# A change to a kernel

A Trainium2 kernel in Tile for eight cores. Each change is traced through the code before it is run; then its result is given, and at the end why.

## The inputs

From the reference program:

~~~python
D_MODEL = 2048
BATCH = 1
SEQ = 256
DEPTH = 2
HEAD_DIM = 128
BRANCH_HEADS = 4
BRANCH_WIDTH = BRANCH_HEADS * HEAD_DIM
N_BRANCH = 4
A_KV_HEADS = 2
A_HALF_WINDOW = 128
B_WIN_ROWS = 8
B_WIN_COLS = 16
C_PATTERNS = ((128, 1), (512, 4), (2048, 16))
C_GROUPS = len(C_PATTERNS)
C_KV_HEADS = BRANCH_HEADS
D_KV_HEADS = 2
GRID_W = 64
ROPE_THETA = 10000.0
Q_BLOCK = 128
NORM_EPS = 1e-6
F32 = jnp.float32
IN_SPLITS = (
    BRANCH_WIDTH, A_KV_HEADS * HEAD_DIM, A_KV_HEADS * HEAD_DIM, BRANCH_WIDTH,
    BRANCH_WIDTH, BRANCH_WIDTH, BRANCH_WIDTH, BRANCH_WIDTH,
    C_GROUPS * BRANCH_WIDTH, C_KV_HEADS * HEAD_DIM, C_KV_HEADS * HEAD_DIM, BRANCH_WIDTH,
    BRANCH_WIDTH, D_KV_HEADS * HEAD_DIM, D_KV_HEADS * HEAD_DIM, BRANCH_WIDTH,
    N_BRANCH * D_MODEL,
)
IN_WIDTH = sum(IN_SPLITS)
IN_OFFSETS = tuple(int(o) for o in np.cumsum(IN_SPLITS)[:-1])
kernel_name = 'hybrid_gated_four_mixer_encoder'
_drawn_inputs = setup_float32
def setup_float32(seed: int = 0) -> dict:
    key = jax.random.key(0)
    ks = jax.random.split(key, 11)
    nrm = jax.random.normal
    return {
        'x': nrm(ks[0], (BATCH, SEQ, D_MODEL), F32),
        'norm_g': 1.0 + 0.02 * nrm(ks[1], (DEPTH, D_MODEL), F32),
        'w_in': nrm(ks[2], (DEPTH, D_MODEL, IN_WIDTH), F32) * D_MODEL ** -0.5,
        'gate_b': 0.1 * nrm(ks[3], (DEPTH, N_BRANCH, D_MODEL), F32),
        'a_sink': 0.5 * nrm(ks[4], (DEPTH, BRANCH_HEADS), F32),
        'b_rpb': 0.1 * nrm(ks[5], (DEPTH, BRANCH_HEADS, 2 * B_WIN_ROWS - 1, 2 * B_WIN_COLS - 1), F32),
        'd_q_norm': 1.0 + 0.02 * nrm(ks[6], (DEPTH, HEAD_DIM), F32),
        'd_k_norm': 1.0 + 0.02 * nrm(ks[7], (DEPTH, HEAD_DIM), F32),
        'w_branch': nrm(ks[8], (DEPTH, N_BRANCH, BRANCH_WIDTH, D_MODEL), F32) * BRANCH_WIDTH ** -0.5,
        'w_out': nrm(ks[9], (DEPTH, D_MODEL, D_MODEL), F32) * D_MODEL ** -0.5,
        'final_norm_g': 1.0 + 0.02 * nrm(ks[10], (D_MODEL,), F32),
    }
def setup_float32(seed=0):
    import zlib
    import numpy as np
    out = dict(_drawn_inputs(seed))
    spreads = {}
    factors = {'norm_g': 8.0,
     'gate_b': 8.0,
     'a_sink': 8.0,
     'b_rpb': 6.749,
     'd_q_norm': 8.0,
     'd_k_norm': 8.0,
     'final_norm_g': 2.865}
    for name, (base, spread) in spreads.items():
        noise = np.random.default_rng([zlib.crc32(name.encode()), seed]).standard_normal(out[name].shape)
        drawn = base * np.exp(spread * noise) if base else spread * noise
        out[name] = __import__('jax').numpy.asarray(drawn.astype(out[name].dtype))
    for name, factor in factors.items():
        out[name] = (out[name] * factor).astype(out[name].dtype)
    return out
def setup_inputs():
    return {k: jnp.asarray(v).astype(jnp.bfloat16) for k, v in setup_float32(0).items()}
~~~

## The kernel

This version passes the check below. Parts that the changes do not touch are left out, as marked.

~~~python
import ml_dtypes
import numpy as np
import concourse.bass as bass
import concourse.tile as tile
from concourse import mybir
BF = mybir.dt.bfloat16
F16 = mybir.dt.float16
F32 = mybir.dt.float32
AF = mybir.ActivationFunctionType
ALU = mybir.AluOpType
AX = mybir.AxisListType
GROUP = [list(range(8))]
# ... lines 13 to 23 left out
def _tables():
# ... lines 25 to 51 left out
    col = t % 64
# ... lines 53 to 79 left out
def kernel(tc, ins, outs):
    nc = tc.nc
    x, w_in = ins["x"], ins["w_in"]
    V, S, P, T, Q = nc.vector, nc.scalar, nc.gpsimd, nc.tensor, nc.sync
    S.preload_act_table_set("natural_log_exp_and_others")
    tab_np, mask_np = _tables()
    tab_d = nc.inline_tensor(tab_np, name="ktab")
    eye_d = nc.inline_tensor(np.eye(128).astype(ml_dtypes.bfloat16), name="keye")
    mask_d = nc.inline_tensor(mask_np, name="kmask")
    pid = Q.snap(Q.partition_id())
    t128 = Q.snap((pid % 4) * 128)
    is2 = Q.snap(pid // 4)
    not2 = Q.snap(1 - is2)
    p128 = Q.snap((pid % 2) * 128)
    dd = Q.snap((pid // 6) * 6656)
    own = Q.snap(pid * 256)
    ctb = Q.snap(t128 + 3584)
    def pick(c_off, t2_off):
        return Q.snap(c_off * not2 + t2_off * is2)
    import contextlib
    with contextlib.ExitStack() as st:
        cst = st.enter_context(tc.sbuf_pool(name="cst", bufs=1))
        wpl = st.enter_context(tc.sbuf_pool(name="wpl", bufs=1))
        wk = st.enter_context(tc.sbuf_pool(name="wk", bufs=2))
        psp = st.enter_context(tc.psum_pool(name="psp", bufs=4))
        psa = st.enter_context(tc.psum_pool(name="psa", bufs=4))
        def pj(shape=(128, 256), dt=F32, name="pj"):
            t = psp.tile([128, 512], dt, name=name, tag="pj")
# ... lines 108 to 124 stand in the diff
        def pace(d):
            for other in ([loads[-2]] if len(loads) >= 2 else []) + ([gate_on[0]] if gate_on[0] is not None else []):
                tc.add_manual_dep(d.ins, other.ins.name,
# ... lines 128 to 153 stand in the diff
        offs["q1"] = pick(ctb + 512, dd + p128 * 2 + 128)
        offs["q2"] = pick(ctb + 1024, t128 + 1536)
# ... lines 156 to 163 stand in the diff
            wb = wpl.tile([128, 16, 256], BF, name=f"wb{l}", tag="wp", bufs=7)
            wbv = ins["w_branch"][l].rearrange("n (m p) d -> p (n m) d", p=128)
            for e in range(2):
                pace(Q.dma_start(out=wb[:, e * 8:e * 8 + 8], in_=wbv[:, e * 8:e * 8 + 8]))
# ... lines 168 to 184 stand in the diff
        for c in range(4):
            for half in range(2):
                xt = pa([128, 2, 256], BF, name="xt")
                for kk in range(2):
                    k = c * 4 + half * 2 + kk
                    for b in range(2):
# ... lines 191 to 205 stand in the diff
        V.tensor_copy(out=idh[:], in_=idf)
        idr = cst.tile([128, 128], BF, name="idr")
        V.tensor_copy(out=idr[:], in_=tab[:, 1416:1544])
        perm16 = cst.tile([128, 2, 128], F16, name="perm16")
        V.tensor_copy(out=perm16[:], in_=tab[:, 0:256].rearrange("p (a q) -> p a q", a=2))
        id5 = cst.tile([128, 128], F32, name="id5")
        P.tensor_scalar(id5[:], idf, 1.0 / 32, None, ALU.mult)
        col = lambda c: tab[:, 1408 + c:1409 + c]
        gbh = cst.tile([128, 16], F32, name="gbh")
# ... lines 215 to 223 stand in the diff
        bias = []
        for l in range(2):
            br = cst.tile([128, 2, 4, 64], BF, name=f"br{l}")
            for r in range(4):
                src = bass.AP(rpb.tensor if hasattr(rpb, "tensor") else rpb,
                              Q.snap((pid % 4) * 465 + (l * 1860 + (7 - r) * 31 + 15 - 63)),
                              [[1, 64], [31, 4], [1, 64]])
                Q.dma_start(out=br[(r % 2) * 64:(r % 2) * 64 + 64, r // 2], in_=src)
            bias.append(br)
        skr = cst.tile([128, 2, 2], BF, name="skr")
        Q.dma_start(out=skr[:], in_=bass.AP(ins["a_sink"].tensor if hasattr(ins["a_sink"], "tensor") else ins["a_sink"],
                                            Q.snap((pid % 2) * 2), [[0, 128], [4, 2], [1, 2]]))
        xo = cst.tile([128, 2, 256], BF, name="xo")
# ... lines 237 to 244 stand in the diff
        for key in ("q0", "k0", "q1", "k1", "q2"):
            load_unit(1, key, offs[key])
        sink = []
        m2 = []
        gqs = []
        for l in range(2):
            sk = cst.tile([128, 3, 2], F32, name=f"sk{l}")
            V.memset(sk[:], NEG)
            for s in range(2):
                for b in range(2):
                    V.tensor_scalar(sk[:, s, b:b + 1], skr[:, l, s:s + 1], col(5), col(6), ALU.mult, ALU.add)
            nsk = cst.tile([128, 3, 2], F32, name=f"nsk{l}")
            V.tensor_scalar(nsk[:], sk[:], -1.0, None, ALU.mult)
            sink.append((sk, nsk))
            mb = cst.tile([128, 2, 256], BF, name=f"mb{l}")
            P.tensor_scalar(mb[:], bias[l][:].rearrange("p b j k -> p b (j k)"), col(7), None, ALU.mult)
            P.tensor_tensor(out=mb[:], in0=mb[:], in1=msk[:, 2], op=ALU.add)
            m2.append(mb)
            gq = cst.tile([128, 2], F32, name=f"gq{l}")
            for a, r in enumerate((34 + l, 36 + l)):
                V.tensor_scalar(gq[:, a:a + 1], vc[:, r:r + 1], col(3), col(4), ALU.mult, ALU.add)
            gp_ps = pa([128, 2], name="gp")
            T.matmul(gp_ps[:], lhsT=perm[0], rhs=gq[:], start=True, stop=True)
# ... lines 268 to 273 stand in the diff
            for a in range(2):
                P.tensor_scalar(tabs[:, 2 * a], tab[:, 256:512], gq[:, a:a + 1], None, ALU.mult)
                P.tensor_scalar(tabs[:, 2 * a + 1], tab[:, 512:768], gp[:, a:a + 1], None, ALU.mult)
            return tabs
        tq = {0: rope_tables(0)}
        xoT = cst.tile([128, 2, 256], BF, name="xoT")
        xo_ps = pa([128, 2, 256], BF, name="xops")
        for eb in range(2):
# ... lines 282 to 287 stand in the diff
            dg = wk.tile([128, 2, 128], F32, name=f"dg{l}", tag="dg_", bufs=1)
            for b in range(2):
                V.tensor_scalar(dg[:, b], idf, ms[:, b:b + 1], None, ALU.mult)
            rp = pa([128, 256], name="rp")
            T.matmul(rp[:], lhsT=ones[:], rhs=dg[:].rearrange("p b q -> p (b q)"), start=True, stop=True)
            R = wk.tile([128, 256], F32, name=f"R{l}", tag="R_", bufs=1)
            S.activation(R[:], rp[:], AF.Ln)
            S.activation(R[:], R[:], AF.Exp, scale=-0.5)
            Ri = wk.tile([128, 256], F32, name=f"Ri{l}", tag="R2_", bufs=1)
            V.tensor_scalar(Ri[:], rp[:], col(1), None, ALU.mult)
            rc = wk.tile([128, 2], F32, name=f"rc{l}", tag="rc_", bufs=1)
            S.activation(rc[:], ms[:], AF.Ln)
# ... lines 300 to 314 stand in the diff
                if lo:
                    T.matmul(ps, lhsT=lw, rhs=hL(k), start=False, stop=(k == order[-1]))
            def unit(ps, w, c0, lo=False):
                for k in order:
                    mm(ps, w, c0, k, lo)
            def rope_a(ps, key, kind):
                U = wk.tile([128, 256], UD, name=f"U{key}", tag="U", bufs=3)
                S.activation(U[:], ps, AF.Copy)
                sq = None
                if kind < 2:
                    sq = wk.tile([128, 256], SD, name=f"sq{key}", tag="sq", bufs=2)
                    S.activation(sq[:], ps, AF.Square)
                return U, sq
            def rope_b(us, key, kind, scale):
                U, sq = us
                _, R, Ri = rstd()
                pp = pa([128, 512], name="pp")
                sel = 0 if kind < 2 else 1
                if kind < 2:
                    T.matmul(pp[:, 256:512], lhsT=one_[:], rhs=sq[:], start=True, stop=True)
                T.matmul(pp[:, 0:256], lhsT=perm[sel] if l == 0 else perm16[:, sel], rhs=U[:], start=True, stop=True)
                if kind < 2:
                    ct, sn = tq[l][:, 2 * kind], tq[l][:, 2 * kind + 1]
                    rf = wk.tile([128, 256], F32, name=f"rf{key}", tag="rf", bufs=2)
# ... lines 339 to 341 left out
                else:
                    ct, sn = tab[:, 768:1024], tab[:, 1024:1280]
                    rf = R
                t1 = wk.tile([128, 256], F32, name=f"t1{key}", tag="t1", bufs=2)
                t2 = wk.tile([128, 256], F32, name=f"t2{key}", tag="t2", bufs=2)
                P.tensor_tensor(out=t1[:], in0=U[:], in1=ct, op=ALU.mult)
                V.tensor_tensor(out=t2[:], in0=pp[:, 0:256], in1=sn, op=ALU.mult)
                V.tensor_tensor(out=t1[:], in0=t1[:], in1=t2[:], op=ALU.add)
                o = wk.tile([128, 256], QD, name=f"r{key}{l}", tag=f"r{key}", bufs=1)
                V.scalar_tensor_tensor(o[:], t1[:], scale, rf[:], ALU.mult, ALU.mult)
# ... lines 352 to 355 left out
            Pm = wk.tile([128, 3, 2, 256], F16, name=f"P{l}", tag="P", bufs=1)
            def scores(j, q, k):
                sp = pa([128, 2, 256], name="sp")
                mk = msk[:, j] if j < 2 else m2[l][:]
                for b in range(2):
                    T.matmul(sp[:, b], lhsT=q[:, b * 128:(b + 1) * 128], rhs=k[:], start=True, stop=False)
                    T.matmul(sp[:, b], lhsT=(idb if j < 2 else idr)[:], rhs=mk[:, b], start=False, stop=True)
                V.tensor_reduce(nm[:, j], sp[:], AX.X, ALU.max, negate=True)
                V.tensor_tensor(out=nm[:, j], in0=nm[:, j], in1=nsk[:, j], op=ALU.min)
                for b in range(2):
                    S.activation(Pm[:, j, b], sp[:, b], AF.Exp, bias=nm[:, j, b:b + 1], accum_out=ls[:, j, b:b + 1])
            def new():
# ... lines 368 to 376 stand in the diff
                unit(pq1[:], W[l, "q1"], 0, lo)
                rq0 = rope_b(uq0, "q0", 0, SCALE)
                rk0 = rope_b(uk0, "k0", 1, 1.0)
                pk1 = new()
                uq1 = rope_a(pq1[:], "q1", 0)
                unit(pk1[:], W[l, "k1"], 0, lo)
# ... lines 383 to 396 stand in the diff
                uq1 = rope_a(pq1[:], "q1", 0)
            rq1 = rope_b(uq1, "q1", 0, SCALE)
            uk1 = rope_a(pk1[:], "k1", 2)
            pq2 = new()
            unit(pq2[:], W[l, "q2"], 0, lo)
            uq2 = rope_a(pq2[:], "q2", 2)
            scores(0, rq0, rk0)
            rk1 = rope_b(uk1, "k1", 2, 1.0)
            scores(1, rq1, rk0)
            vv = wk.tile([128, 2, 2, 128], F16, name=f"vv{l}", tag="vv", bufs=1)
            fv = wk.tile([128, 2, 2, 128], F16, name=f"fv{l}", tag="fv", bufs=1)
            rc, R, _ = rstd()
# ... lines 409 to 415 stand in the diff
                P.tensor_scalar(fv[:, b], vv[:, b], col(2), None, ALU.mult)
            scores(2, rq2, rk1)
            def silu(ps, shape, name):
                rb = R[:] if len(shape) == 2 else R[:].rearrange("p (o f) -> p o f", o=1).broadcast_to(shape)
                zr = wk.tile(shape, F32, name="zr" + name, tag="zr" + name, bufs=1)
                V.tensor_tensor(out=zr[:], in0=ps[:], in1=rb, op=ALU.mult)
                tz = wk.tile(shape, F32, name="tz" + name, tag="gr" if len(shape) == 3 else "gm", bufs=2)
                S.activation(tz[:], zr[:], AF.Exp, scale=-1.0)
                P.tensor_scalar(tz[:], tz[:], 2.0 ** 60, None, ALU.min)
                S.activation(tz[:], tz[:], AF.Ln, bias=1.0)
                S.activation(tz[:], tz[:], AF.Exp, scale=-1.0)
# ... lines 427 to 434 stand in the diff
            V.tensor_tensor(out=c1[:], in0=c1[:], in1=nm[:, 2], op=ALU.min)
            e1 = wk.tile([128, 3, 2], F32, name=f"e1{l}", bufs=1)
            es = wk.tile([128, 3, 2], F32, name=f"es{l}", bufs=1)
            V.tensor_tensor(out=nM[:], in0=c1[:].rearrange("p (o b) -> p o b", o=1).broadcast_to([128, 3, 2]), in1=nm[:], op=ALU.subtract)
            S.activation(e1[:], nM[:], AF.Exp, scale=col(2))
            V.tensor_tensor(out=es[:], in0=nm[:], in1=sk[:], op=ALU.add)
            S.activation(es[:], es[:], AF.Exp)
            tt = wk.tile([128, 3, 2], F32, name=f"tt{l}", bufs=1)
            V.tensor_tensor(out=tt[:], in0=e1[:], in1=ls[:], op=ALU.mult)
            ts = wk.tile([128, 2], F32, name=f"ts{l}", bufs=1)
            V.tensor_tensor(out=ts[:], in0=tt[:, 0], in1=tt[:, 1], op=ALU.add)
            V.tensor_tensor(out=ts[:], in0=ts[:], in1=tt[:, 2], op=ALU.add)
            LL = wk.tile([128, 3, 2], F32, name=f"LL{l}", bufs=1)
            V.tensor_tensor(out=LL[:], in0=ts[:].rearrange("p (o b) -> p o b", o=1).broadcast_to([128, 3, 2]), in1=tt[:], op=ALU.subtract)
            V.scalar_tensor_tensor(LL[:], LL[:], col(2), tt[:], ALU.mult, ALU.add)
            V.tensor_tensor(out=LL[:], in0=LL[:], in1=es[:], op=ALU.add)
            V.reciprocal(out=LL[:], in_=LL[:])
            V.tensor_tensor(out=LL[:], in0=LL[:], in1=e1[:], op=ALU.mult)
            Ds = []
            for j in range(3):
                D = wk.tile([128, 2, 128], F16, name=f"D{j}", tag=f"D{j}", bufs=1)
# ... lines 456 to 464 stand in the diff
                for kb in range(2):
                    for b in range(2):
                        T.matmul(pt[:, kb, b * 128:(b + 1) * 128], lhsT=Pm[:, j, b, kb * 128:(kb + 1) * 128], rhs=Ds[j][:, b], start=True, stop=True)
                s_ = wk.tile([128, 2, 256], F16, name=f"pts{j}", tag=f"pts{j}", bufs=1)
                if j == 1:
                    V.tensor_copy(out=s_[:], in_=pt[:])
# ... lines 471 to 496 stand in the diff
                terms = [(vv, 0, 0), (fv, 0, 1), (fv, 1, 2)] if j == 0 else ([(vv, 0, 1)] if j == 1 else [(vv, 1, 2)])
# ... lines 498 to 623 stand in the diff
            ev4h = ev4[b][:].bitcast(F16)
            ss2 = wk.tile([128, 1], F32, name="ss2", tag="ss2", bufs=2)
            rcf = wk.tile([128, 1], F32, name="rcf", tag="rcf", bufs=2)
            V.tensor_reduce(ss2[:], ev4[b][:, :, 128:129].rearrange("p r o -> p o r"), AX.X, ALU.add)
            V.tensor_scalar(rcf[:], ss2[:], 1.0 / (2048 * 256), EPS / 256, ALU.mult, ALU.add)
            S.activation(rcf[:], rcf[:], AF.Ln)
            S.activation(rcf[:], rcf[:], AF.Exp, scale=-0.5)
            V.tensor_scalar(ob[:, b, 0:1280].rearrange("p (r f) -> p r f", r=5), ev4h[:, 0:5, 0:256], rcf[:], None, ALU.mult)
            S.activation(ob[:, b, 1280:2048].rearrange("p (r f) -> p r f", r=3), ev4h[:, 5:8, 0:256], AF.Copy, scale=rcf[:])
            Q.dma_start(out=ov[:, b], in_=ob[:, b])
~~~

## The check

Each version is built for the chip and then run in the instruction-level simulator with its race detector on. The run must end, and the outputs must be finite and agree with the reference within bounds. A version can fail by a data race, a semaphore race, a deadlock, NaN or inf, wrong values, a read of memory that it has not written, or a refusal by the build. The simulator fills memory that was never written with NaN and refuses most reads of bytes that still belong to an earlier tile. Tile gives a tile its slot at its first write; tiles of one tag take their slots in the order in which the code first writes them, while other ready work may be reordered; a deadlock over slots is found when the kernel is built.

## Change 1, to the kernel above

~~~diff
--- before.py
+++ after.py
@@ -108,17 +108,25 @@
             return t[:, 0:256] if len(shape) == 2 else t[:].rearrange("p (a f) -> p a f", a=2)
         def pa(shape=(128, 512), dt=F32, name="pa"):
             return psa.tile(list(shape), dt, name=name, tag="pa")
+        idb = cst.tile([128, 128], BF, name="idb")
+        S.dma_start(out=idb[:], in_=eye_d[:, :])
+        vg = cst.tile([16, 128], BF, name="vg")
+        Q.dma_start(out=vg[:], in_=ins["norm_g"][0].rearrange("(k p) -> k p", p=128))
+        ones = cst.tile([128, 128], F32, name="ones")
+        onesb = cst.tile([128, 128], BF, name="onesb")
+        V.memset(onesb[:], 1.0)
+        V.memset(ones[:], 1.0)
+        warm = pa([128, 128], name="warm")
+        for i in range(40):
+            T.matmul(warm[:], lhsT=onesb[:], rhs=onesb[:], start=True, stop=True)
+        vr = cst.tile([40, 128], BF, name="vr")
         xs = cst.tile([128, 2, 2048], BF, name="xs", tag="big8")
         xv = x[0].rearrange("(b p) d -> p b d", p=128)
         for c in range(4):
             Q.dma_start(out=xs[:, :, c * 512:(c + 1) * 512], in_=xv[:, :, c * 512:(c + 1) * 512])
-        idb = cst.tile([128, 128], BF, name="idb")
-        S.dma_start(out=idb[:], in_=eye_d[:, :])
-        vr = cst.tile([40, 128], BF, name="vr")
-        S.dma_start(out=vr[0:16, :], in_=ins["norm_g"][0].rearrange("(k p) -> k p", p=128))
-        S.dma_start(out=vr[16:32, :], in_=ins["gate_b"][:, :, :].rearrange("l n (b p) -> (l n b) p", p=128))
-        S.dma_start(out=vr[34:36, :], in_=ins["d_q_norm"][:, :])
-        S.dma_start(out=vr[36:38, :], in_=ins["d_k_norm"][:, :])
+        S.dma_start(out=vr[0:16, :], in_=ins["gate_b"][:, :, :].rearrange("l n (b p) -> (l n b) p", p=128))
+        S.dma_start(out=vr[18:20, :], in_=ins["d_q_norm"][:, :])
+        S.dma_start(out=vr[20:22, :], in_=ins["d_k_norm"][:, :])
         W = {}
         loads = []
         gate_on = [None]
@@ -128,26 +136,30 @@
                                   mybir.DependencyInfo(mybir.DependencyClass.Sync, mybir.DependencyReason.DATA),
                                   reason="pace")
             loads.append(d)
-        def fetch(dst, src, e, paced):
-            d = Q.dma_start(out=dst, in_=src.rearrange("(r e p) c -> e p r c", e=2, p=128)[e])
+        def fetch(w, c, src, h, paced, by_k=False):
+            if by_k:
+                for e in range(2):
+                    Q.dma_start(out=w[:, e, 4 * h:4 * h + 4, c], in_=src.rearrange("(r e p) c -> e p r c", e=2, p=128)[e][:, 4 * h:4 * h + 4])
+                return
+            d = Q.dma_start(out=w[:, h, :, c], in_=src.rearrange("(r e p) c -> e p r c", e=2, p=128)[h])
             if paced:
                 pace(d)
         def load_unit(l, key, off, paced=True):
             w = wpl.tile([128, 2, 8, 128], BF, name=f"w{key}{l}", tag="wu", bufs=7)
             for e in range(2):
-                fetch(w[:, e], w_in[l, :, bass.ds(off, 128)], e, paced)
+                fetch(w, slice(0, 128), w_in[l, :, bass.ds(off, 128)], e, paced)
             W[l, key] = w
         def load_pair(l, key, off, paced=True):
             w = wpl.tile([128, 2, 8, 256], BF, name=f"w{key}{l}", tag="wp", bufs=7)
             for e in range(2):
-                fetch(w[:, e], w_in[l, :, bass.ds(off, 256)], e, paced)
+                fetch(w, slice(0, 256), w_in[l, :, bass.ds(off, 256)], e, paced)
             W[l, key] = w
-        def load_v(l, off0, off1, paced=True):
-            w = wpl.tile([128, 2, 8, 256], BF, name=f"wv{l}", tag="wp", bufs=7)
+        def load_two(l, key, off0, off1, paced=True):
+            w = wpl.tile([128, 2, 8, 256], BF, name=f"w{key}{l}", tag="wp", bufs=7)
             for i, o in enumerate((off0, off1)):
                 for e in range(2):
-                    fetch(w[:, e, :, i * 128:(i + 1) * 128], w_in[l, :, bass.ds(o, 128)], e, paced)
-            W[l, "v"] = w
+                    fetch(w, slice(i * 128, (i + 1) * 128), w_in[l, :, bass.ds(o, 128)], e, paced)
+            W[l, key] = w
         offs = {}
         offs["q0"] = pick(ctb, dd + p128 * 2)
         offs["k0"] = pick(ctb + 1536, dd + p128 + 512)
@@ -156,8 +168,8 @@
         offs["k1"] = pick(ctb + 1536, t128 + 2048)
         offs["v0"] = pick(ctb + 2048, dd + p128 + 768)
         offs["v1"] = pick(ctb + 2048, t128 + 2560)
-        offs["z01"] = pick(ctb + 2560, dd + p128 * 2 + 1024)
-        offs["z2"] = pick(ctb + 2560, t128 + 3072)
+        offs["z0"] = pick(ctb + 2560, dd + p128 * 2 + 1024)
+        offs["z1"] = pick(t128 + 3072, dd + p128 * 2 + 1152)
         for n in range(4):
             offs["g", n] = Q.snap(own + (8192 + n * 2048))
         def load_w_rest(l):
@@ -168,17 +180,22 @@
             W[l, "wb"] = wb
             wo = wpl.tile([128, 2, 8, 256], BF, name=f"wo{l}", tag="wp", bufs=7)
             for e in range(2):
-                fetch(wo[:, e], ins["w_out"][l], e, True)
+                fetch(wo, slice(0, 256), ins["w_out"][l], e, True)
             W[l, "wo"] = wo
-        Q.dma_start(out=vr[32:34, :], in_=ins["norm_g"][1, bass.ds(own, 256)].rearrange("(k p) -> k p", p=128))
-        load_unit(0, "q0", offs["q0"], False)
-        load_unit(0, "k0", offs["k0"], False)
+        for key in ("q0", "k0"):
+            W[0, key] = wpl.tile([128, 2, 8, 128], BF, name=f"w{key}0", tag="wu", bufs=7)
+        for h in range(2):
+            for key in ("q0", "k0"):
+                fetch(W[0, key], slice(0, 128), w_in[0, :, bass.ds(offs[key], 128)], h, False, by_k=True)
+        load_unit(0, "q1", offs["q1"], False)
+        Q.dma_start(out=vr[16:18, :], in_=ins["norm_g"][1, bass.ds(own, 256)].rearrange("(k p) -> k p", p=128))
         tab = cst.tile([128, 1544], F32, name="tab")
         Q.dma_start(out=tab[:], in_=tab_d[bass.ds(pid, 1)].rearrange("o p w -> (o p) w"))
-        vT = pa([128, 40], BF, name="vT")
-        T.transpose(vT[:, 0:38], vr[0:38, :], idb[0:38, 0:38])
         vc = cst.tile([128, 40], F32, name="vc")
-        V.tensor_copy(out=vc[:, 0:38], in_=vT[:, 0:38])
+        gT = pa([128, 16], BF, name="gT")
+        T.transpose(gT[:], vg[:], idb[0:16, 0:16])
+        g0c = cst.tile([128, 16], F32, name="g0c")
+        V.tensor_copy(out=g0c[:], in_=gT[:])
         hh = [cst.tile([128, 8, 256], F16, name=f"hh{i}", tag=f"hh{i}") for i in range(2)]
         hl = [cst.tile([128, 8, 256], F16, name=f"hl{i}", tag=f"hl{i}") for i in range(2)]
         ssq = cst.tile([128, 2], F32, name="ssq")
@@ -191,15 +208,17 @@
                         T.transpose(xt[:, kk, b * 128:(b + 1) * 128], xs[:, b, k * 128:(k + 1) * 128], idb[:])
                 for kk in range(2):
                     k = c * 4 + half * 2 + kk
-                    S.activation(hh[k // 8][:, k % 8], xt[:, kk], AF.Copy, scale=vc[:, k:k + 1])
-                    V.scalar_tensor_tensor(hl[k // 8][:, k % 8], xt[:, kk], vc[:, k:k + 1], hh[k // 8][:, k % 8], ALU.mult, ALU.subtract)
+                    last = S.activation(hh[k // 8][:, k % 8], xt[:, kk], AF.Copy, scale=g0c[:, k:k + 1])
+                    V.scalar_tensor_tensor(hl[k // 8][:, k % 8], xt[:, kk], g0c[:, k:k + 1], hh[k // 8][:, k % 8], ALU.mult, ALU.subtract)
         for b in range(2):
             jk = wk.tile([128, 2048], BF, name="jk", tag="ev20", bufs=1)
-            S.activation(jk[:], xs[:, b], AF.Square, accum_out=ssq[:, b:b + 1])
-        ones = cst.tile([128, 128], F32, name="ones")
-        V.memset(ones[:], 1.0)
-        onesb = cst.tile([128, 128], BF, name="onesb")
-        V.memset(onesb[:], 1.0)
+            sq_ = S.activation(jk[:], xs[:, b], AF.Square, accum_out=ssq[:, b:b + 1])
+            tc.add_manual_dep(sq_.ins, last.ins.name,
+                              mybir.DependencyInfo(mybir.DependencyClass.Sync, mybir.DependencyReason.DATA),
+                              reason="after x^T")
+        vT = pa([128, 40], BF, name="vT")
+        T.transpose(vT[:, 16:38], vr[0:22, :], idb[0:22, 0:22])
+        V.tensor_copy(out=vc[:, 16:38], in_=vT[:, 16:38])
         idf = tab[:, 1280:1408]
         perm = [tab[:, 0:128], tab[:, 128:256]]
         idh = cst.tile([128, 128], F16, name="idh")
@@ -215,9 +234,9 @@
         P.tensor_scalar(gbh[:], vc[:, 16:32], -1.0, None, ALU.mult)
         g1s = cst.tile([128, 2], F32, name="g1s")
         P.tensor_scalar(g1s[:], vc[:, 32:34], 1.0 / 16, None, ALU.mult)
-        for key in ("q1", "k1", "q2"):
+        for key in ("k1", "q2"):
             load_unit(0, key, offs[key], False)
-        load_v(0, offs["v0"], offs["v1"], False)
+        load_two(0, "v", offs["v0"], offs["v1"], False)
         msk = cst.tile([128, 3, 2, 256], BF, name="msk")
         Q.dma_start(out=msk[:], in_=mask_d[bass.ds(pid, 1)].rearrange("o p s b k -> (o p) s b k"))
         rpb = ins["b_rpb"]
@@ -237,8 +256,7 @@
         Q.dma_start(out=xo[:], in_=xv[:, :, bass.ds(own, 256)])
         gfb = cst.tile([128, 256], BF, name="gfb")
         Q.dma_start(out=gfb[:], in_=ins["final_norm_g"][:].rearrange("(o d) -> o d", o=1).broadcast_to([128, 256]))
-        load_pair(0, "z01", offs["z01"])
-        load_unit(0, "z2", offs["z2"])
+        load_two(0, "z", offs["z0"], offs["z1"])
         for n in range(4):
             load_pair(0, f"g{n}", offs["g", n])
         load_w_rest(0)
@@ -268,6 +286,10 @@
             gp = cst.tile([128, 2], F32, name=f"gpp{l}")
             V.tensor_copy(out=gp[:], in_=gp_ps[:])
             gqs.append((gq, gp))
+        nc32 = cst.tile([128, 1], F32, name="nc32")
+        V.tensor_scalar(nc32[:], col(7), 1.0 / 32, None, ALU.mult)
+        g2s = cst.tile([128, 2], F32, name="g2s")
+        V.tensor_scalar(g2s[:], vc[:, 32:34], 2.0, None, ALU.mult)
         def rope_tables(l):
             gq, gp = gqs[l]
             tabs = cst.tile([128, 4, 256], F32, name=f"rt{l}", tag="rt")
@@ -282,6 +304,9 @@
             for b in range(2):
                 T.transpose(xo_ps[:, eb, b * 128:(b + 1) * 128], xo[:, b, eb * 128:(eb + 1) * 128], idb[:])
         V.tensor_copy(out=xoT[:], in_=xo_ps[:])
+        xog = cst.tile([128, 2, 256], F32, name="xog", tag="jx")
+        for eb in range(2):
+            V.tensor_scalar(xog[:, eb], xoT[:, eb], g1s[:, eb:eb + 1], None, ALU.mult)
         def make_rstd(ss, scale, l):
             ms = wk.tile([128, 2], F32, name=f"ms{l}", tag="ms_", bufs=1)
             V.tensor_scalar(ms[:], ss, 1.0 / (2048 * scale), EPS / scale, ALU.mult, ALU.add)
@@ -300,15 +325,15 @@
             S.activation(rc[:], rc[:], AF.Exp, scale=-0.5)
             return rc, R, Ri
         def gather(cc, i, ev, send, pat):
-            inc = cc.remote_dma_broadcast_einops(ev[:], send[:], remote_sem=cc.sems[i], repeat=pat)
-            return lambda: cc.wait_inc(cc.sems[i], inc, acquire=[ev[:]])
-        def layer(l, hT, hL, rstd, xres):
+            inc = cc.remote_dma_broadcast_einops(ev, send, remote_sem=cc.sems[i], repeat=pat)
+            return lambda: cc.wait_inc(cc.sems[i], inc, acquire=[ev])
+        def layer(l, hT, hL, hB, rstd, xres):
             lo = hL is not None
             QD = F32 if l == 0 else F16
             UD = F32 if l == 0 else F16
             SD = F32 if l == 0 else BF
             one_ = ones if l == 0 else onesb
-            order = [0, 2, 4, 6, 8, 10, 12, 14, 1, 3, 5, 7, 9, 11, 13, 15] if l else list(range(16))
+            order = list(range(16))
             def mm(ps, w, c0, k, lo=False):
                 lw = w[:, k % 2, k // 2, c0:c0 + 128]
                 T.matmul(ps, lhsT=lw, rhs=hT(k), start=(k == order[0]), stop=(k == order[-1] and not lo))
@@ -368,9 +393,11 @@
                 return pj([128, 256], name="u")
             pq0, pk0 = new(), new()
             if l == 0:
-                for k in order:
-                    mm(pq0[:], W[l, "q0"], 0, k, lo)
-                    mm(pk0[:], W[l, "k0"], 0, k, lo)
+                for h in range(2):
+                    for src in (hT, hL):
+                        for ps, key in ((pq0, "q0"), (pk0, "k0")):
+                            for k in order[8 * h:8 * h + 8]:
+                                T.matmul(ps[:], lhsT=W[l, key][:, k % 2, k // 2], rhs=src(k), start=(k == 0 and src is hT), stop=(k == 15 and src is hL))
                 pq1 = new()
                 uq0 = rope_a(pq0[:], "q0", 0)
                 uk0 = rope_a(pk0[:], "k0", 1)
@@ -383,14 +410,12 @@
             else:
                 pq1, pk1 = new(), new()
                 four = [(pq0, "q0"), (pk0, "k0"), (pq1, "q1"), (pk1, "k1")]
-                for ps, key in four:
-                    for k in order[:8]:
-                        mm(ps[:], W[l, key], 0, k)
-                for ps, key in four:
-                    for k in order[8:]:
-                        mm(ps[:], W[l, key], 0, k)
-                    if key == "k0":
-                        uq0 = rope_a(pq0[:], "q0", 0)
+                for b in range(2):
+                    for ps, key in four:
+                        for k in order:
+                            T.matmul(ps[:, b * 128:(b + 1) * 128], lhsT=W[l, key][:, k % 2, k // 2], rhs=hB(k, b), start=(k == 0), stop=(k == 15))
+                        if b and key == "k0":
+                            uq0 = rope_a(pq0[:], "q0", 0)
                 uk0 = rope_a(pk0[:], "k0", 1)
                 rq0 = rope_b(uq0, "q0", 0, SCALE)
                 rk0 = rope_b(uk0, "k0", 1, 1.0)
@@ -409,7 +434,7 @@
             for b in range(2):
                 ps = pj([128, 256], name="v")
                 for k in order:
-                    T.matmul(ps[:], lhsT=hT(k)[:, b * 128:(b + 1) * 128], rhs=W[l, "v"][:, k % 2, k // 2], start=(k == order[0]), stop=(k == order[-1]))
+                    T.matmul(ps[:], lhsT=hB(k, b), rhs=W[l, "v"][:, k % 2, k // 2], start=(k == order[0]), stop=(k == order[-1]))
                 if b == 0:
                     rq2 = rope_b(uq2, "q2", 2, SCALE)
                 S.activation(vv[:, b], ps[:].rearrange("p (s d) -> p s d", s=2), AF.Copy, scale=rc[:, b:b + 1])
@@ -427,8 +452,8 @@
                 P.tensor_tensor(out=zr[:], in0=zr[:], in1=tz[:], op=ALU.mult)
                 return zr
             pz = pj([128, 2, 256], name="z01")
-            unit(pz[:, 0], W[l, "z01"], 0)
-            unit(pz[:, 1], W[l, "z01"], 128)
+            unit(pz[:, 0], W[l, "z"], 0)
+            unit(pz[:, 1], W[l, "z"], 128)
             nM = wk.tile([128, 3, 2], F32, name=f"nM{l}", bufs=1)
             c1 = wk.tile([128, 2], F32, name=f"c1{l}", bufs=1)
             V.tensor_tensor(out=c1[:], in0=nm[:, 0], in1=nm[:, 1], op=ALU.min)
@@ -456,9 +481,32 @@
                 for b in range(2):
                     V.tensor_scalar(D[:, b], idh[:], LL[:, j, b:b + 1], None, ALU.mult)
                 Ds.append(D)
-            sz01 = silu(pz, [128, 2, 256], "a")
-            pz2 = new()
-            unit(pz2[:], W[l, "z2"], 0)
+            sz = silu(pz, [128, 2, 256], "a")
+            tg = {}
+            def gate_mm(n, b=None):
+                ps = pj([128, 2, 256], name="g")
+                for db in range(2):
+                    for k in order:
+                        lw = W[l, f"g{n}"][:, k % 2, k // 2, db * 128:(db + 1) * 128]
+                        if b is None:
+                            T.matmul(ps[:, db], lhsT=lw, rhs=hT(k), start=(k == 0), stop=(k == 15))
+                        else:
+                            T.matmul(ps[:, db, 0:128], lhsT=lw, rhs=hB(k, b), start=(k == 0), stop=(k == 15))
+                return ps
+            def gate_fn(n, ps, b=None):
+                w_, o_ = (256, 0) if b is None else (128, b * 128)
+                gr_ = wk.tile([128, 2, 256], F32, name="gr", tag="gr", bufs=2)
+                gr = gr_[:, :, 0:w_]
+                V.tensor_tensor(out=gr, in0=ps[:, :, 0:w_], in1=R[:, o_:o_ + w_].rearrange("p (o f) -> p o f", o=1).broadcast_to([128, 2, w_]), op=ALU.mult)
+                for db in range(2):
+                    c = l * 8 + n * 2 + db
+                    S.activation(gr[:, db], gr[:, db], AF.Exp, scale=-1.0, bias=gbh[:, c:c + 1])
+                V.tensor_scalar(gr, gr, 2.0 ** 60, None, ALU.min)
+                S.activation(gr, gr, AF.Ln, bias=1.0)
+                t_ = wk.tile([128, 2, w_], F32, name=f"tg{n}{b}", tag=f"tg{n}{b or 0}", bufs=1)
+                S.activation(t_[:], gr, AF.Exp, scale=-1.0)
+                tg[n, b] = t_
+            g0 = gate_mm(0)
             pts = []
             for j in range(3):
                 pt = pa([128, 2, 256], name="pt")
@@ -471,26 +519,6 @@
                 else:
                     S.activation(s_[:], pt[:], AF.Copy)
                 pts.append(s_)
-            sz2 = silu(pz2, [128, 256], "b")
-            szs = [sz01[:, 0], sz01[:, 1], sz2[:]]
-            tg = {}
-            def gate_mm(db, h):
-                ps = pj([128, 2, 256], name="g")
-                for i in range(2):
-                    unit(ps[:, i], W[l, f"g{2 * h + i}"], db * 128)
-                return ps
-            def gate_fn(db, h, ps):
-                gr = wk.tile([128, 2, 256], F32, name="gr", tag="gr", bufs=2)
-                V.tensor_tensor(out=gr[:], in0=ps[:], in1=R[:].rearrange("p (o f) -> p o f", o=1).broadcast_to([128, 2, 256]), op=ALU.mult)
-                for i in range(2):
-                    c = l * 8 + (2 * h + i) * 2 + db
-                    S.activation(gr[:, i], gr[:, i], AF.Exp, scale=-1.0, bias=gbh[:, c:c + 1])
-                V.tensor_scalar(gr[:], gr[:], 2.0 ** 60, None, ALU.min)
-                S.activation(gr[:], gr[:], AF.Ln, bias=1.0)
-                t_ = wk.tile([128, 2, 256], F32, name=f"tg{db}{h}", tag=f"tg{db}{h}", bufs=1)
-                S.activation(t_[:], gr[:], AF.Exp, scale=-1.0)
-                tg[db, h] = t_
-            g00 = gate_mm(0, 0)
             send1 = wk.tile([128, 3, 256], F16, name=f"send1{l}", tag="send1", bufs=1)
             for j in range(3):
                 yp = pa([128, 256], name="yp")
@@ -498,126 +526,125 @@
                 mms = [(t_, vi, pi, kb) for (t_, vi, pi) in terms for kb in range(2)]
                 for i_, (t_, vi, pi, kb) in enumerate(mms):
                     T.matmul(yp[:], lhsT=t_[:, kb, vi], rhs=pts[pi][:, kb], start=(i_ == 0), stop=(i_ == len(mms) - 1))
-                V.scalar_tensor_tensor(send1[:, j], yp[:], 1.0 / 32, szs[j], ALU.mult, ALU.mult)
-            gate_fn(0, 0, g00)
+                if j == 0:
+                    V.scalar_tensor_tensor(send1[:, 0], yp[:], 1.0 / 32, sz[:, 0], ALU.mult, ALU.mult)
+                elif j == 1:
+                    ya = wk.tile([128, 256], F32, name="ya", tag="gm", bufs=2)
+                    V.tensor_scalar(ya[:], yp[:], nc32[:], col(2), ALU.mult, ALU.add)
+                    V.tensor_tensor(out=send1[:, 1], in0=ya[:], in1=sz[:, 1], op=ALU.mult)
+                else:
+                    send1_end = S.activation(send1[:, 2], yp[:], AF.Copy, scale=1.0 / 32)
+            gate_fn(0, g0)
             ev1 = wk.tile([128, 8, 3, 256], F16, name=f"ev1{l}", tag="ev1", bufs=1)
             with tc.collective(replica_groups=GROUP, shared_outs=[ev1[:]], sems=1) as cc:
-                gather(cc, 0, ev1, send1, "R p a f -> S p R a f")()
-            g01 = gate_mm(0, 1)
-            gate_fn(0, 1, g01)
-            g10 = gate_mm(1, 0)
-            gate_fn(1, 0, g10)
+                gather(cc, 0, ev1[:], send1[:], "R p a f -> S p R a f")()
+            if l == 0:
+                gate_on[0] = send1_end
+                load_two(1, "v", offs["v0"], offs["v1"])
+            yzb = wk.tile([128, 4, 256], F16, name=f"yzb{l}", tag="yzb", bufs=1)
+            V.tensor_tensor(out=yzb[:], in0=ev1[:, 4:8, 2], in1=ev1[:, 0:4, 1], op=ALU.mult)
+            for n in (1, 2):
+                gate_fn(n, gate_mm(n))
+            gate_fn(3, gate_mm(3, 0), 0)
             srcs = {(0, 0): (4, 0), (0, 1): (4, 1), (0, 2): (5, 0), (0, 3): (5, 1),
                     (3, 0): (6, 0), (3, 1): (6, 1), (3, 2): (7, 0), (3, 3): (7, 1)}
             for h in range(4):
-                srcs[1, h] = (4 + h, 2)
                 srcs[2, h] = (h, 0)
             wb = W[l, "wb"]
-            def branch(db, dst):
+            def branch(b, dst):
                 acc = None
-                first = None
-                for n in range(4):
+                for n in (0, 2, 1, 3):
                     ps = pj([128, 256], name="br")
-                    for m in range(4):
-                        r_, s_ = srcs[n, m]
-                        d_ = T.matmul(ps[:], lhsT=wb[:, n * 4 + m, db * 128:(db + 1) * 128], rhs=ev1[:, r_, s_], start=(m == 0), stop=(m == 3))
-                        first = first or d_
-                    g_ = wk.tile([128, 256], F32, name="gm", tag="gm", bufs=2)
-                    V.tensor_tensor(out=g_[:], in0=ps[:], in1=tg[db, n // 2][:, n % 2], op=ALU.mult)
+                    for db in range(2):
+                        for m in range(4):
+                            yz = yzb[:, m] if n == 1 else ev1[:, srcs[n, m][0], srcs[n, m][1]]
+                            T.matmul(ps[:, db * 128:(db + 1) * 128], lhsT=wb[:, n * 4 + m, db * 128:(db + 1) * 128], rhs=yz[:, b * 128:(b + 1) * 128], start=(m == 0), stop=(m == 3))
+                    gate = tg[3, b] if n == 3 else tg[n, None][:, :, b * 128:(b + 1) * 128]
+                    g_ = wk.tile([128, 2, 128], F32, name="gm", tag="gm", bufs=2)
+                    V.tensor_tensor(out=g_[:], in0=ps[:].rearrange("p (a q) -> p a q", a=2), in1=gate[:] if n == 3 else gate, op=ALU.mult)
                     if acc is None:
                         acc = g_
                     else:
-                        to = dst if n == 3 else wk.tile([128, 256], F32, name="ga", tag="ga", bufs=2)
+                        to = dst if n == 3 else wk.tile([128, 2, 128], F32, name="ga", tag="ga", bufs=2)
                         V.tensor_tensor(out=to[:], in0=acc[:], in1=g_[:], op=ALU.add)
                         acc = to
-                return first
-            send2 = [wk.tile([128, 256], F16, name=f"send2{db}{l}", tag=f"send2{db}", bufs=1) for db in range(2)]
-            ev2 = [wk.tile([128, 8, 256], F16, name=f"ev2{db}{l}", tag=f"ev2{db}", bufs=1) for db in range(2)]
-            first = branch(0, send2[0])
-            if l == 0:
-                gate_on[0] = first
-                load_v(1, offs["v0"], offs["v1"])
+            send2 = [wk.tile([128, 2, 128], F16, name=f"send2{b}{l}", tag=f"send2{b}", bufs=1) for b in range(2)]
+            ev2 = [wk.tile([128, 8, 2, 128], F16, name=f"ev2{b}{l}", tag=f"ev2{b}", bufs=1) for b in range(2)]
+            branch(0, send2[0])
             with tc.collective(replica_groups=GROUP, shared_outs=[ev2[0][:], ev2[1][:]], sems=2) as cc:
-                wait_a = gather(cc, 0, ev2[0], send2[0], "R p f -> S p R f")
-                g11 = gate_mm(1, 1)
-                gate_fn(1, 1, g11)
+                wait_a = gather(cc, 0, ev2[0][:], send2[0][:], "R p a f -> S p R a f")
+                gate_fn(3, gate_mm(3, 1), 1)
                 branch(1, send2[1])
-                wait_b = gather(cc, 1, ev2[1], send2[1], "R p f -> S p R f")
+                wait_b = gather(cc, 1, ev2[1][:], send2[1][:], "R p a f -> S p R a f")
                 wait_a()
                 wait_b()
             wo = W[l, "wo"]
             if l == 0:
                 x1 = cst.tile([128, 2, 256], F32, name="x1")
-                ps = [pj([128, 256], name="wo") for eb in range(2)]
-                def out_half(eb, db):
-                    for r in range(8):
-                        T.matmul(ps[eb][:], lhsT=wo[:, db, r, eb * 128:(eb + 1) * 128], rhs=ev2[db][:, r], start=(db == 0 and r == 0), stop=(db == 1 and r == 7))
-                out_half(0, 0)
-                out_half(1, 0)
-                s3a = cst.tile([128, 256], F16, name="s3a")
-                s3b = cst.tile([128, 130], F32, name="s3b")
-                s3 = [s3a[:], s3b[:].bitcast(F16)[:, 0:256]]
-                ev3a = cst.tile([128, 8, 256], F16, name="ev3a", tag="hh0")
-                ev3b = cst.tile([128, 8, 130], F32, name="ev3b", tag="hh1")
-                sqx = [wk.tile([128, 256], F32, name=f"sqx{eb}", tag="sq", bufs=2) for eb in range(2)]
-                with tc.collective(replica_groups=GROUP, shared_outs=[ev3a[:], ev3b[:]], sems=2) as cc:
-                    for eb in range(2):
-                        out_half(eb, 1)
-                        V.scalar_tensor_tensor(x1[:, eb], ps[eb][:], 32.0, xres[:, eb], ALU.mult, ALU.add)
-                        V.tensor_scalar(s3[eb], x1[:, eb], g1s[:, eb:eb + 1], None, ALU.mult)
-                        S.activation(sqx[eb][:], x1[:, eb], AF.Square)
-                        if eb == 0:
-                            wait_a = gather(cc, 0, ev3a, s3a, "R p f -> S p R f")
+                s3 = cst.tile([128, 2, 130], F32, name="s3")
+                ev3 = cst.tile([128, 2, 8, 130], F32, name="ev3", tag="big8")
+                with tc.collective(replica_groups=GROUP, shared_outs=[ev3[:]], sems=2) as cc:
                     sp = pa([128, 2], name="ssp")
                     for b in range(2):
+                        bs = slice(b * 128, (b + 1) * 128)
+                        ps = pj([128, 256], name="wo")
                         for eb in range(2):
-                            T.matmul(sp[:, b:b + 1], lhsT=sqx[eb][:, b * 128:(b + 1) * 128], rhs=ones[:, 0:1], start=(eb == 0), stop=(eb == 1))
-                    V.tensor_copy(out=s3b[:, 128:130], in_=sp[:])
-                    wait_b = gather(cc, 1, ev3b, s3b, "R p f -> S p R f")
+                            es_ = slice(eb * 128, (eb + 1) * 128)
+                            for r in range(8):
+                                for db in range(2):
+                                    T.matmul(ps[:, es_], lhsT=wo[:, db, r, es_], rhs=ev2[b][:, r, db], start=(r == 0 and db == 0), stop=(r == 7 and db == 1))
+                        for eb in range(2):
+                            es_ = slice(eb * 128, (eb + 1) * 128)
+                            V.scalar_tensor_tensor(s3[:, b, eb * 64:(eb + 1) * 64].bitcast(F16), ps[:, es_], g2s[:, eb:eb + 1], xog[:, eb, bs], ALU.mult, ALU.add)
+                        if b == 0:
+                            wait_a = gather(cc, 0, ev3[:, 0, :, 0:128], s3[:, 0, 0:128], "R p f -> S p R f")
+                        sqx = wk.tile([128, 2, 128], F32, name=f"sqx{b}", tag="sq", bufs=2)
+                        for eb in range(2):
+                            V.scalar_tensor_tensor(x1[:, eb, bs], ps[:, eb * 128:(eb + 1) * 128], 32.0, xres[:, eb, bs], ALU.mult, ALU.add)
+                        S.activation(sqx[:], x1[:, :, bs], AF.Square)
+                        for eb in range(2):
+                            T.matmul(sp[:, b:b + 1], lhsT=sqx[:, eb], rhs=ones[:, 0:1], start=(eb == 0), stop=(eb == 1))
+                    V.tensor_copy(out=s3[:, 1, 128:130], in_=sp[:])
+                    wait_b = gather(cc, 1, ev3[:, 1], s3[:, 1], "R p f -> S p R f")
                     wait_a()
                     wait_b()
-                return x1, ev3a, ev3b
+                return x1, ev3
             ev4 = [cst.tile([128, 8, 129], F32, name=f"ev4{b}", tag=f"hl{b}") for b in range(2)]
             s4 = [cst.tile([128, 129], F32, name=f"s4{b}") for b in range(2)]
-            ps = [pj([128, 256], name="wo") for b in range(2)]
-            def out_half1(b, db):
-                for r in range(8):
-                    T.matmul(ps[b][:], lhsT=ev2[db][:, r, b * 128:(b + 1) * 128], rhs=wo[:, db, r], start=(db == 0 and r == 0), stop=(db == 1 and r == 7), skip_group_check=True)
-            for b in range(2):
-                out_half1(b, 0)
-                for eb in range(2):
-                    T.matmul(ps[b][:, eb * 128:(eb + 1) * 128], lhsT=xres[:, eb, b * 128:(b + 1) * 128], rhs=id5[:], start=False, stop=False, skip_group_check=True)
             with tc.collective(replica_groups=GROUP, shared_outs=[ev4[0][:], ev4[1][:]], sems=2) as cc:
                 waits = []
                 for b in range(2):
-                    out_half1(b, 1)
-                    V.scalar_tensor_tensor(s4[b][:].bitcast(F16)[:, 0:256], ps[b][:], 2.0, gfb[:], ALU.mult, ALU.mult)
+                    ps = pj([128, 256], name="wo")
+                    for k in range(16):
+                        T.matmul(ps[:], lhsT=ev2[b][:, k // 2, k % 2], rhs=wo[:, k % 2, k // 2], start=(k == 0), stop=(k == 15), skip_group_check=True)
+                        if k == 0:
+                            for eb in range(2):
+                                T.matmul(ps[:, eb * 128:(eb + 1) * 128], lhsT=xres[:, eb, b * 128:(b + 1) * 128], rhs=id5[:], start=False, stop=False, skip_group_check=True)
+                    V.scalar_tensor_tensor(s4[b][:].bitcast(F16)[:, 0:256], ps[:], 2.0, gfb[:], ALU.mult, ALU.mult)
                     jq = wk.tile([128, 256], F32, name="jq", tag="gm", bufs=2)
-                    s4s = wk.tile([128, 1], F32, name="s4s", tag="s4s", bufs=2)
-                    S.activation(jq[:], ps[b][:], AF.Square, scale=32.0, accum_out=s4s[:])
-                    V.tensor_copy(out=s4[b][:, 128:129], in_=s4s[:])
-                    waits.append(gather(cc, b, ev4[b], s4[b], "R p f -> S p R f"))
+                    S.activation(jq[:], ps[:], AF.Square, scale=32.0, accum_out=s4[b][:, 128:129])
+                    waits.append(gather(cc, b, ev4[b][:], s4[b][:], "R p f -> S p R f"))
                 for w_ in waits:
                     w_()
             return ev4
         r0 = make_rstd(ssq[:], 1.0, 0)
-        x1, ev3a, ev3b = layer(0, lambda k: hh[k // 8][:, k % 8], lambda k: hl[k // 8][:, k % 8], lambda: r0, xoT)
-        gate_on[0] = None
+        x1, ev3 = layer(0, lambda k: hh[k // 8][:, k % 8], lambda k: hl[k // 8][:, k % 8],
+                        lambda k, b: hh[k // 8][:, k % 8, b * 128:(b + 1) * 128], lambda: r0, xoT)
         tq[1] = rope_tables(1)
-        load_pair(1, "z01", offs["z01"])
-        load_unit(1, "z2", offs["z2"])
+        load_two(1, "z", offs["z0"], offs["z1"])
         for n in range(4):
             load_pair(1, f"g{n}", offs["g", n])
         load_w_rest(1)
-        ev3bh = ev3b[:].bitcast(F16)
+        ev3h = ev3[:].bitcast(F16)
         r1 = []
         def rstd1():
             if not r1:
                 ss1 = cst.tile([128, 2], F32, name="ss1")
-                V.tensor_reduce(ss1[:], ev3b[:, :, 128:130].rearrange("p r b -> p b r"), AX.X, ALU.add)
+                V.tensor_reduce(ss1[:], ev3[:, 1, :, 128:130].rearrange("p r b -> p b r"), AX.X, ALU.add)
                 r1.append(make_rstd(ss1[:], 256.0, 1))
             return r1[0]
-        ev4 = layer(1, lambda k: ev3bh[:, k // 2, 0:256] if k % 2 else ev3a[:, k // 2], None, rstd1, x1)
+        ev4 = layer(1, lambda k: ev3h[:, :, k // 2, (k % 2) * 128:(k % 2) * 128 + 128], None,
+                    lambda k, b: ev3h[:, b, k // 2, (k % 2) * 128:(k % 2) * 128 + 128], rstd1, x1)
         ob = cst.tile([128, 2, 2048], BF, name="ob", tag="big8")
         ov = outs[0][0].rearrange("(b p) d -> p b d", p=128)
         for b in range(2):
~~~

### Trace

1. Hunks in order.
- Setup: `idb`, `vg`, `ones`, `onesb` and 40 warm matmuls come before `xs`; `vr` shrinks to 22 used rows.
- `fetch` takes tile, column slice, half and `by_k`; `load_v` becomes `load_two`; the offset `z1` replaces `z2`.
- `q0`/`k0` of layer 0 load by k halves; `g0c` replaces `vc[:, 0:16]`; the Squares get a manual dependency; `vT` moves later.
- New `nc32`, `g2s`, `xog` (tag `jx`); `gather` takes APs.
- `layer` gains `hB`; layer 0 q0/k0 and layer 1 q/k matmuls are reordered.
- Gates go per n; `send1` slots 1 and 2 change meaning; `yzb` is added.
- `branch`, `send2`, `ev2` go per token block b instead of per db.
- Layer 0's tail uses one `s3` and one `ev3` (tag `big8`); layer 1's tail accumulates in one loop.

2. Vectors. `vr` rows 0:16 hold gate_b, 16:18 norm_g[1], 18:20 d_q_norm, 20:22 d_k_norm. The transpose reads `vr[0:22, :]`, all written, into `vT[:, 16:38]`. So `vc` 16..31 is gate_b, 32..33 norm_g[1], 34..35 q norm, 36..37 k norm. Readers are `vc[:, 16:32]`, `vc[:, 32:34]`, and `vc[:, r:r + 1]` with r = 34+l and 36+l. Does anyone still read `vc[:, 0:16]`? The two scale readers now take `g0c[:, k:k + 1]`, k = 0..15, copied from the transpose of `vg`, which has all 16 rows. The bf16 transpose starts at byte 32 with an even count of 22, so its word pairs stay aligned as the Trainium skill's PSUM page requires.

3. Warm matmuls. `warm` is 128 fp32 columns of one bank, each matmul start and stop, on `onesb` after its memset. Nobody reads it; its `pa` slot frees after the last write. Four slots then serve `gT` and the eight `xt` in code order, and `vT` after them. No cycle: `vT` needs only `vr` DMAs and `idb`.

4. `fetch`. With `by_k`, h=0 writes `w[:, e, 0:4, c]` for e = 0, 1 from r 0..3; h=1 writes r 4..7. Row (2r+e)*128+p is k = 2r+e, and the matmuls use `[:, k % 2, k // 2]`. The first half of `order`, k 0..7, needs r 0..3. All sixteen blocks are filled. `load_two` fills columns 0:128 and 128:256 for both e.

5. Weight slots. `wu` gets five units per layer, ten over seven slots; reuse waits on q0, k0, q1 of layer 0, consumed early. `wp` in order: v, z, g0..g3, wb, then wo in v's slot; layer 1's v takes z's slot. That v load waits on `send1_end`, which follows z's use and needs no layer 1 load. Leaving `gate_on[0]` set afterwards only adds an already satisfied edge.

6. Squares. `sq_` waits on `last`, the final ACT copy of the x^T loop, earlier on the same queue. `last` needs transposes and `g0c`, none of which needs `ssq`. The edge points backwards, and nothing that `last` needs waits for the Squares, so it makes no cycle.

7. Layer 0 q0/k0. For h=0: hT k 0..7 for q0 (start at k=0), same for k0, then hL k 0..7; h=1 repeats with k 8..15, stop at k=15 on hL. `pq0` and `pk0` are separate 2 KiB `pj` banks, so one start cannot clear the other's bits. Each output gets 32 terms.

8. Layer 1 q/k: `ps[:, b * 128:(b + 1) * 128]`, with a start for b=0 and again for b=1 in one bank. Does the second start spoil the first half? The skill's PSUM page says `first_mm` clears bits and not data; the b=0 group stopped at k=15 before it. `uq0` reads after q0 and k0 of b=1. Four tiles use exactly four `pj` slots, and `pq2` waits for a `rope_a` reader.

9. Does branch 1 get the right gate? On cores 0..3 `z1` is `t128 + 3072`, head pid of mixer B, which cores 4..7 formerly loaded as `z2`. On cores 4..7 `z0` and `z1` are the old two halves (+1024, +1152). Slot 1 is `(yp*nc32 + col(2)) * sz[:, 1]`. From `fv` and `mb`, col(2) appears to mark cores 0..3 and col(7) the others; the table lines are left out. Then cores 0..3 send the bare silu, and cores 4..7 send yp/32 times silu. Slot 2 is ungated yp/32. `yzb[:, m]` multiplies core 4+m slot 2 by core m slot 1: heads m and m. The other sources are core 0..3 slot 0 and core 4..7 slots 0 and 1, still gated. Both `tensor_scalar` pointers are fp32, and the single PSUM input is legal.

10. Gates. `gate_mm(n)` puts db 0 and 1 in one bank, sequential groups. Bias column l*8+n*2+db matches gate_b's (l n b) order. Tags are tg00, tg10, tg20 at 2048 bytes and tg30, tg31 at 1024. `gate_mm(3, 1)` sits in the second collective and needs only g3 and `hB`; `branch(1)` follows it.

11. `branch(b)`: each db half is a four-matmul group; the gate for n<3 is sliced at b*128, and n=3 is already 128 wide. `gm` with two slots: acc of n=0, g of n=2, then `ga`; n=1 takes the slot freed by the first add. The n=3 sum goes to `send2[b]`. No wait runs backward.

12. Layer 0 tail. x1*g1/16 = ps*2*g1 + x*g1/16: `g2s` and `xog` supply both terms. `s3[:, b, 0:64]` and `64:128` as fp16 are 256 values. Gather 0 sends `s3[:, 0, 0:128]`, gather 1 all 130 of `s3[:, 1]`, whose last two come from `sp`. Is `ev3[:, 0, :, 128:130]`, never written and on former `xs` bytes, read? `ev3h` reads fp16 columns 0..255, that is fp32 0..127; the sums come from `ev3[:, 1, :, 128:130]`. For k=15: rank 7, columns 128..255, feature 1920+p, correct. For `sp`, column b=0 is finished before b=1's start.

13. Tag `big8`: `xs` 8192 bytes, `ev3` 2*8*130*4 = 8320, `ob` 8192. `xs` is last read by the Squares and `ev3` by layer 1 matmuls, before `ob`. Remote writes are announced through `shared_outs=[ev3[:]]`. `hT(k)` is now [128,2,128] against a [128,256] output: 256 elements on both sides, partitions from dim 0. The Trainium skill does not say whether a builder compares the ranks; this stays a small doubt. No printed tile besides `xog` uses `jx`.

14. Layer 1 tail. k=0 starts over all 256 columns, the identity terms add x1/32, and k=1..15 accumulate. `accum_out` writes fp32 column 128 of `s4[b]`, apart from the fp16 bytes 0..511, before the gather. Growth is chiefly `yzb` 2048 and `xog` 2048 less the 1024 of `zrb`; a total cannot be formed.

15. Weighing. No access lacks a writer and no accumulation group is broken. The riskiest new access is `ev3` with its hole, closed by the fp16 range 0..255 in `ev3h` and the `[:, 1, :, 128:130]` read. What remains is the builder's view of the three-dimensional moving operand and of space. The forecast is a pass.

Verdict before the run: it passes the check (chance of passing: 79 in 100).

### Result

The version was refused by the build.

~~~text
ValueError: Not enough space for pool "wk" with 71.75 kb per partition, max_allocated=0 in MemoryType.SB. There was 70.3125 kb per partition left
Pool allocated at kernel.py:115
~~~

## Trying a fix

The message says that pool `wk` needs 71.75 kb per partition and 70.3125 kb remain, so 1.4375 kb, or 1472 bytes, are missing. Change 1 grows both sides. In `wk`, `yzb` has a slot of its own: 4*256*2 = 2048 bytes, while the removed `zrb` gave back only 1024. In `cst`, taken before `wk`, `xog` likely adds 2048, `vg` 256, and `big8` grows by 128. The repair has to give back 1472 bytes. `Pm` in tag `P` has 3*2*256*2 = 3072 bytes and is last read by the `pt` matmuls. These feed `pts`, `send1` and the gather whose `ev1` is read by the write of `yzb`. The next `Pm` is written in layer 1, after both branches. Putting `yzb` in tag `P` therefore removes 2048 bytes without shortening a live tile.

~~~diff
--- before.py
+++ after.py
@@ -542,5 +542,5 @@
                 gate_on[0] = send1_end
                 load_two(1, "v", offs["v0"], offs["v1"])
-            yzb = wk.tile([128, 4, 256], F16, name=f"yzb{l}", tag="yzb", bufs=1)
+            yzb = wk.tile([128, 4, 256], F16, name=f"yzb{l}", tag="P", bufs=1)
             V.tensor_tensor(out=yzb[:], in0=ev1[:, 4:8, 2], in1=ev1[:, 0:4, 1], op=ALU.mult)
             for n in (1, 2):
~~~

`wk` falls by 2 kb to 69.75 kb, 0.5625 kb below what remains. Tag `P` is first written in the order `Pm`, `yzb`, `Pm`, `yzb`. Each writer already depends on data that follow the previous tile's last read, so the sharing should add no cycle. The main risk is a fault that the space refusal hid: the three-dimensional moving operand of layer 1, the `ev3` gathers, or a value in the new gating through `col(7)`. Chance of passing: 77 in 100.

The patched version passed the check.

The run confirms that tag `P` for `yzb` frees enough room; the patched version was not run on a chip. The patch cures the fault and gives up no overlap, since the data already order the shared slot's users. "likely" for `xog` rests on left-out lines, which could hold another user of tag "jx". Tag "wu", with five units per layer over seven slots, is another place.

## Why change 1 failed

A pool's space is the sum over its tags of the largest tile times `bufs`, in 32-byte steps, and the pools opened earlier take their share first. The count in full also holds, in "cst", `g0c` with 64 bytes, `nc32` and `g2s` with 64, and tag "hh1", which falls by 64: 2,496 more there. "wk" grows by 960 once `s4s` is taken off. That makes 3,456 bytes, so the kernel before the change had 1,984 spare, which protected it.

On a chip. The build refuses this version, so no program exists and nothing reaches a chip.

The trace in hindsight. Step 14 went wrong: "a total cannot be formed". It set `yzb` and `xog` against `zrb`, about 3 KiB of net growth, and never compared that with the room.

The room could be counted. The skill's SBUF page gives about 208 KiB usable. "wpl" is 7*4,096 + 7*8,192 = 86,016 bytes. The printed "cst" tiles come to about 54,816. "wk" comes to 73,472, exactly the reported need, if `jk` and `ev2` share tag "ev20", small per-layer tiles count once for each layer, and the unprinted `nm` and `ls` take 32 bytes each in each layer. The sum, about 214,304, exceeds about 208 KiB.

Step 14 also left out `vg`, `g0c`, `nc32` and `g2s`. Step 13 gave the 8,320 bytes of `ev3` and noted that no other printed tile uses `jx`, but drew no total from either. Lifetimes, which it did follow for "big8", would also have shown that `yzb` in the patched version can use the slot of `Pm`.

To carry over. When a change adds tiles under new tags or enlarges the largest tile of a tag, add up every pool by tag times `bufs`, in bytes, against the 208 KiB or so of the skill's SBUF page, even if a few small tiles are unseen. A tag whose tile is dead while the new one lives, as `P` is for `yzb`, or one that has lost a user, as "wu" lost `z2`, shows where room may be found.
